# Compressed-attention score matmuls regrouped over PSUM banks, and the HGRN2 tree masks expanded on chip from packed constants

A Trainium2 kernel in Tile, reviewed for correctness before it was run.

## The reference

~~~python
import jax, jax.numpy as jnp
from jax import lax
import numpy as np
D_MODEL = 2048
BATCH = 1
SEQ = 256
DEPTH = 2
CONV_CH = D_MODEL // 2
CONV_WIDTH = 31
NSA_HEADS = 16
NSA_HEAD_DIM = 64
NSA_KV_GROUPS = 4
NSA_HPG = NSA_HEADS // NSA_KV_GROUPS
NSA_Q = NSA_HEADS * NSA_HEAD_DIM
NSA_KV = NSA_KV_GROUPS * NSA_HEAD_DIM
CMP_STRIDE = 16
CMP_BLOCK = 2 * CMP_STRIDE
CMP_HIDDEN = 256
SLC_BLOCK = 64
SLC_TOPK = 16
WINDOW = 512
Q_BLOCK = 128
FORCE_SCORE = 1.0e3
MIX_WIDTH = CONV_CH + NSA_Q
EVEN_SPLITS = (2 * CONV_CH, NSA_Q, NSA_KV, NSA_KV, NSA_KV, NSA_KV, NSA_KV, NSA_KV, 3 * NSA_HEADS)
EVEN_IN = 2 * CONV_CH + NSA_Q + 6 * NSA_KV + 3 * NSA_HEADS
HG_HEADS = 16
HG_DK = 128
HG_DV = D_MODEL // HG_HEADS
HG_CHUNK = 64
ODD_SPLITS = (HG_HEADS * HG_DK, HG_HEADS * HG_DK, HG_HEADS * HG_DV, HG_HEADS * HG_DV)
ODD_IN = 2 * HG_HEADS * HG_DK + 2 * HG_HEADS * HG_DV
FFN_HIDDEN = ((8 * D_MODEL // 3 + 255) // 256) * 256
N_EVEN = (DEPTH + 1) // 2
N_ODD = DEPTH // 2
EPS = 1e-6
TINY = 1e-30
kernel_name = "hybrid_conv_nsa_hgrn2_trunk"
def _split_cols(u, sizes):
    offs = np.cumsum(np.array(sizes))[:-1].tolist()
    return jnp.split(u, offs, axis=-1)
def rmsnorm(x, w):
    xf = x.astype(jnp.float32)
    y = xf * lax.rsqrt(jnp.mean(xf * xf, axis=-1, keepdims=True) + EPS)
    return (y * w.astype(jnp.float32)).astype(x.dtype)
def alibi_slopes(n_heads):
    return 2.0 ** (-8.0 * jnp.arange(1, n_heads + 1, dtype=jnp.float32) / n_heads)
def masked_softmax(s, mask):
    s = jnp.where(mask, s, -jnp.inf)
    m = jnp.max(s, axis=-1, keepdims=True)
    m = jnp.where(jnp.isfinite(m), m, 0.0)
    p = jnp.exp(s - m)
    return p / jnp.maximum(jnp.sum(p, axis=-1, keepdims=True), TINY)
def conformer_conv(u, conv_w, conv_b, ln_w, ln_b):
    a, g = jnp.split(u, 2, axis=-1)
    h = a * jax.nn.sigmoid(g)
    h = lax.conv_general_dilated(h, conv_w.astype(h.dtype), window_strides=(1,),
                                 padding=[(CONV_WIDTH - 1, 0)],
                                 dimension_numbers=('NWC', 'WIO', 'NWC'),
                                 feature_group_count=CONV_CH) + conv_b
    hf = h.astype(jnp.float32)
    mu = jnp.mean(hf, axis=-1, keepdims=True)
    var = jnp.mean(jnp.square(hf - mu), axis=-1, keepdims=True)
    hn = (hf - mu) * lax.rsqrt(var + EPS) * ln_w + ln_b
    return jax.nn.silu(hn).astype(u.dtype)
def compress_blocks(kv, pos, w1, b1, w2, b2):
    B, S, G, Dh = kv.shape
    halves = kv.reshape(B, S // CMP_STRIDE, CMP_STRIDE, G, Dh)
    blocks = jnp.concatenate([halves[:, :-1], halves[:, 1:]], axis=2)
    blocks = blocks + pos[None, None, :, None, :]
    flat = blocks.transpose(0, 1, 3, 2, 4).reshape(B, S // CMP_STRIDE - 1, G, CMP_BLOCK * Dh)
    return jax.nn.silu(flat @ w1 + b1) @ w2 + b2
def nsa_attention(q, k_cmp, v_cmp, k_slc, v_slc, k_win, v_win, gates):
    f32 = jnp.float32
    B, S = q.shape[:2]
    G, HPG, DH = NSA_KV_GROUPS, NSA_HPG, NSA_HEAD_DIM
    n_cmp = S // CMP_STRIDE - 1
    n_slc = S // SLC_BLOCK
    n_top = min(SLC_TOPK, n_slc)
    slopes = alibi_slopes(NSA_HEADS).reshape(G, HPG)
    q = q.astype(f32) * DH ** -0.5
    k_cmp = k_cmp.astype(f32)
    v_cmp = v_cmp.astype(f32)
    cmp_end = jnp.arange(n_cmp) * CMP_STRIDE + (CMP_BLOCK - 1)
    ci = jnp.arange(n_cmp)[:, None] * CMP_STRIDE
    sj = jnp.arange(n_slc)[None, :] * SLC_BLOCK
    overlap = ((ci < sj + SLC_BLOCK) & (ci + CMP_BLOCK > sj)).astype(f32)
    def to_blocks(t):
        return t.astype(f32).reshape(B, n_slc, SLC_BLOCK, G, DH).transpose(0, 3, 1, 2, 4).reshape(
            B, G, n_slc, SLC_BLOCK * DH)
    ks_blk, vs_blk = to_blocks(k_slc), to_blocks(v_slc)
    gather = jax.vmap(jax.vmap(lambda blk, ix: blk[ix]))
    pad = ((0, 0), (WINDOW, 0), (0, 0), (0, 0))
    kw_pad = jnp.pad(k_win.astype(f32), pad)
    vw_pad = jnp.pad(v_win.astype(f32), pad)
    nk = n_top * SLC_BLOCK
    def block(qb):
        t0 = qb * Q_BLOCK
        t = t0 + jnp.arange(Q_BLOCK)
        qblk = lax.dynamic_slice_in_dim(q, t0, Q_BLOCK, axis=1)
        gblk = lax.dynamic_slice_in_dim(gates, t0, Q_BLOCK, axis=1)
        dist = (t[:, None] - cmp_end[None, :]).astype(f32)
        s = jnp.einsum('bqghd,bngd->bghqn', qblk, k_cmp) - slopes[None, :, :, None, None] * dist
        p_cmp = masked_softmax(s, dist >= 0)
        o_cmp = jnp.einsum('bghqn,bngd->bqghd', p_cmp, v_cmp)
        imp = jnp.einsum('bgqn,nj->bgqj', jnp.sum(p_cmp, axis=2), overlap)
        cur = (t // SLC_BLOCK)[:, None]
        j = jnp.arange(n_slc)[None, :]
        forced = (j == 0) | (j == cur) | (j == cur - 1)
        imp = jnp.where(forced, FORCE_SCORE, jnp.where(j > cur, -1.0, imp))
        _, idx = lax.top_k(imp, n_top)
        flat_idx = idx.reshape(B, G, Q_BLOCK * n_top)
        k_sel = gather(ks_blk, flat_idx).reshape(B, G, Q_BLOCK, nk, DH)
        v_sel = gather(vs_blk, flat_idx).reshape(B, G, Q_BLOCK, nk, DH)
        pos = (idx[..., None] * SLC_BLOCK + jnp.arange(SLC_BLOCK)).reshape(B, G, Q_BLOCK, nk)
        dist = (t[None, None, :, None] - pos).astype(f32)
        s = jnp.einsum('bqghd,bgqmd->bghqm', qblk, k_sel) - slopes[None, :, :, None, None] * dist[:, :, None]
        p = masked_softmax(s, (dist >= 0)[:, :, None])
        o_slc = jnp.einsum('bghqm,bgqmd->bqghd', p, v_sel)
        kwin = lax.dynamic_slice_in_dim(kw_pad, t0, WINDOW + Q_BLOCK, axis=1)
        vwin = lax.dynamic_slice_in_dim(vw_pad, t0, WINDOW + Q_BLOCK, axis=1)
        kpos = t0 - WINDOW + jnp.arange(WINDOW + Q_BLOCK)
        dist = t[:, None] - kpos[None, :]
        mask = (dist >= 0) & (dist < WINDOW) & (kpos[None, :] >= 0)
        s = jnp.einsum('bqghd,bkgd->bghqk', qblk, kwin) - slopes[None, :, :, None, None] * dist.astype(f32)
        p = masked_softmax(s, mask)
        o_win = jnp.einsum('bghqk,bkgd->bqghd', p, vwin)
        o = (gblk[:, :, 0, :, :, None] * o_cmp + gblk[:, :, 1, :, :, None] * o_slc
             + gblk[:, :, 2, :, :, None] * o_win)
        return o.reshape(B, Q_BLOCK, NSA_Q)
    out = lax.map(block, jnp.arange(S // Q_BLOCK))
    return out.transpose(1, 0, 2, 3).reshape(B, S, NSA_Q)
def even_mixer(h, w_in, conv_w, conv_b, ln_w, ln_b, cmp_pos, cmp_w1, cmp_b1, cmp_w2, cmp_b2, w_out):
    B, S, _ = h.shape
    u = h @ w_in
    a_in, q, kc, vc, ks, vs, kw, vw, g = _split_cols(u, EVEN_SPLITS)
    a_out = conformer_conv(a_in, conv_w, conv_b, ln_w, ln_b)
    def kv(t):
        return t.reshape(B, S, NSA_KV_GROUPS, NSA_HEAD_DIM)
    k_cmp = compress_blocks(kv(kc), cmp_pos[0], cmp_w1[0], cmp_b1[0], cmp_w2[0], cmp_b2[0])
    v_cmp = compress_blocks(kv(vc), cmp_pos[1], cmp_w1[1], cmp_b1[1], cmp_w2[1], cmp_b2[1])
    gates = jax.nn.sigmoid(g.astype(jnp.float32)).reshape(B, S, 3, NSA_KV_GROUPS, NSA_HPG)
    b_out = nsa_attention(q.reshape(B, S, NSA_KV_GROUPS, NSA_HPG, NSA_HEAD_DIM), k_cmp, v_cmp,
                          kv(ks), kv(vs), kv(kw), kv(vw), gates).astype(h.dtype)
    return jnp.concatenate([a_out, b_out], axis=-1) @ w_out
def odd_mixer(h, w_in, lb, gnorm_w, w_out):
    f32 = jnp.float32
    B, S, _ = h.shape
    q, f_logit, i, g = _split_cols(h @ w_in, ODD_SPLITS)
    f = lb + (1.0 - lb) * jax.nn.sigmoid(f_logit.astype(f32))
    log_f = jnp.log(jnp.maximum(f, TINY))
    k = 1.0 - f
    n_chunk = S // HG_CHUNK
    def chunks(t, d):
        return t.astype(f32).reshape(B, n_chunk, HG_CHUNK, HG_HEADS, d).transpose(1, 0, 3, 2, 4)
    xs = (chunks(q, HG_DK), chunks(k, HG_DK), chunks(log_f, HG_DK), chunks(i, HG_DV))
    causal = jnp.tril(jnp.ones((HG_CHUNK, HG_CHUNK), dtype=bool))[:, :, None]
    def step(state, inp):
        qc, kc, gc, ic = inp
        Gc = jnp.cumsum(gc, axis=2)
        o_inter = jnp.einsum('bhtk,bhkv->bhtv', qc * jnp.exp(Gc), state)
        decay = jnp.exp(jnp.where(causal, Gc[:, :, :, None, :] - Gc[:, :, None, :, :], -jnp.inf))
        a = jnp.einsum('bhtk,bhsk,bhtsk->bhts', qc, kc, decay)
        o_intra = jnp.einsum('bhts,bhsv->bhtv', a, ic)
        g_last = Gc[:, :, -1, :]
        state = (jnp.exp(g_last)[..., None] * state
                 + jnp.einsum('bhsk,bhsv->bhkv', kc * jnp.exp(g_last[:, :, None, :] - Gc), ic))
        return state, o_inter + o_intra
    s0 = jnp.zeros((B, HG_HEADS, HG_DK, HG_DV), f32)
    _, o = lax.scan(step, s0, xs)
    o = o.transpose(1, 0, 3, 2, 4).reshape(B, S, HG_HEADS, HG_DV)
    o = o * lax.rsqrt(jnp.mean(o * o, axis=-1, keepdims=True) + EPS) * gnorm_w.astype(f32).reshape(HG_HEADS, HG_DV)
    o = (o.reshape(B, S, HG_HEADS * HG_DV) * jax.nn.silu(g.astype(f32))).astype(h.dtype)
    return o @ w_out
def swiglu(h, w_gu, w_down):
    a, b = jnp.split(h @ w_gu, 2, axis=-1)
    return (jax.nn.silu(a) * b) @ w_down
def setup_inputs(seed: int = 0) -> dict:
    key = jax.random.key(seed)
    ks = jax.random.split(key, 20)
    dh = NSA_HEAD_DIM
    def nrm(k, shape, scale):
        return jax.random.normal(k, shape, jnp.float32) * scale
    return {
        "x": nrm(ks[0], (BATCH, SEQ, D_MODEL), 1.0),
        "norm_w": 1.0 + nrm(ks[1], (DEPTH, 2, D_MODEL), 0.02),
        "final_norm_w": 1.0 + nrm(ks[2], (D_MODEL,), 0.02),
        "ev_w_in": nrm(ks[3], (N_EVEN, D_MODEL, EVEN_IN), D_MODEL ** -0.5),
        "ev_conv_w": nrm(ks[4], (N_EVEN, CONV_WIDTH, 1, CONV_CH), CONV_WIDTH ** -0.5),
        "ev_conv_b": nrm(ks[5], (N_EVEN, CONV_CH), 0.02),
        "ev_conv_ln_w": 1.0 + nrm(ks[6], (N_EVEN, CONV_CH), 0.02),
        "ev_conv_ln_b": nrm(ks[7], (N_EVEN, CONV_CH), 0.02),
        "ev_cmp_pos": nrm(ks[8], (N_EVEN, 2, CMP_BLOCK, dh), 0.1),
        "ev_cmp_w1": nrm(ks[9], (N_EVEN, 2, CMP_BLOCK * dh, CMP_HIDDEN), (CMP_BLOCK * dh) ** -0.5),
        "ev_cmp_b1": nrm(ks[10], (N_EVEN, 2, CMP_HIDDEN), 0.02),
        "ev_cmp_w2": nrm(ks[11], (N_EVEN, 2, CMP_HIDDEN, dh), CMP_HIDDEN ** -0.5),
        "ev_cmp_b2": nrm(ks[12], (N_EVEN, 2, dh), 0.02),
        "ev_w_out": nrm(ks[13], (N_EVEN, MIX_WIDTH, D_MODEL), MIX_WIDTH ** -0.5),
        "od_w_in": nrm(ks[14], (N_ODD, D_MODEL, ODD_IN), D_MODEL ** -0.5),
        "od_lb_gamma": nrm(ks[15], (DEPTH, HG_HEADS * HG_DK), 0.5),
        "od_gnorm_w": 1.0 + nrm(ks[16], (N_ODD, HG_HEADS * HG_DV), 0.02),
        "od_w_out": nrm(ks[17], (N_ODD, HG_HEADS * HG_DV, D_MODEL), (HG_HEADS * HG_DV) ** -0.5),
        "ffn_w_gu": nrm(ks[18], (DEPTH, D_MODEL, 2 * FFN_HIDDEN), D_MODEL ** -0.5),
        "ffn_w_down": nrm(ks[19], (DEPTH, FFN_HIDDEN, D_MODEL), FFN_HIDDEN ** -0.5),
    }
def reference(x, norm_w, final_norm_w, ev_w_in, ev_conv_w, ev_conv_b, ev_conv_ln_w, ev_conv_ln_b,
              ev_cmp_pos, ev_cmp_w1, ev_cmp_b1, ev_cmp_w2, ev_cmp_b2, ev_w_out,
              od_w_in, od_lb_gamma, od_gnorm_w, od_w_out, ffn_w_gu, ffn_w_down):
    lb_all = jnp.cumsum(jax.nn.softmax(od_lb_gamma.astype(jnp.float32), axis=0), axis=0)
    lb_all = lb_all - lb_all[0]
    for layer in range(DEPTH):
        h = rmsnorm(x, norm_w[layer, 0])
        if layer % 2 == 0:
            e = layer // 2
            x = x + even_mixer(h, ev_w_in[e], ev_conv_w[e], ev_conv_b[e], ev_conv_ln_w[e], ev_conv_ln_b[e],
                               ev_cmp_pos[e], ev_cmp_w1[e], ev_cmp_b1[e], ev_cmp_w2[e], ev_cmp_b2[e], ev_w_out[e])
        else:
            o = layer // 2
            x = x + odd_mixer(h, od_w_in[o], lb_all[layer], od_gnorm_w[o], od_w_out[o])
        h = rmsnorm(x, norm_w[layer, 1])
        x = x + swiglu(h, ffn_w_gu[layer], ffn_w_down[layer])
    return rmsnorm(x, final_norm_w)
_drawn_inputs = setup_inputs
def setup_inputs(seed=0):
    import zlib
    import numpy as np
    out = dict(_drawn_inputs(seed))
    spreads = {}
    factors = {'final_norm_w': 2.765,
     'ev_conv_ln_w': 3.846,
     'ev_conv_ln_b': 4.551,
     'ev_cmp_b1': 8.0,
     'ev_cmp_b2': 5.024,
     'od_gnorm_w': 6.31}
    for name, (base, spread) in spreads.items():
        noise = np.random.default_rng([zlib.crc32(name.encode()), seed]).standard_normal(out[name].shape)
        drawn = base * np.exp(spread * noise) if base else spread * noise
        out[name] = __import__('jax').numpy.asarray(drawn.astype(out[name].dtype))
    for name, factor in factors.items():
        out[name] = (out[name] * factor).astype(out[name].dtype)
    return out
~~~

## The kernel before

This version failed with a data race:

~~~text
PsumBankConflict: PSUM bank conflict (core 0): PE WRITE(mx_547_2707) and the earlier PE WRITE(mx_547_2707) both use PSUM bank 7, partitions 0-31, and nothing orders them: the earlier instruction is PE instruction #1199 and engine PE is only synchronized with PE instructions through #1169. PSUM collision: two Tensor Engine matmuls from different row tiles (stationary operands at SBUF partitions 0 and 64, tiling mode 64x128) write the same PSUM bank quadrant (partitions 0-127 and 0-127) without ordering. The PE array runs different row tiles of one tiling mode concurrently; on trn2 this is NRT error 1004 (PSUM_COLLISION) at 4 or more fp32 columns per matmul and silently wrong sums at 1-2 columns. Order the two with a semaphore wait, or put them on different banks. (neuron-cc's scheduler fences such pairs, in a pass concourse does not run; Tile serializes the accesses to each PSUM bank.)
Prior Instruction I-2719 :  PE Matmult wait:S[DVE_49]>=379 out=[dt.float32@mx_547_2707_set+48:[[512, 128], [1, 16]]] in=[dt.float32r@kcmp_321_1439_set:[[64, 64], [1, 16]], dt.float32r@mhl11_532_2658_set+256:[[512, 64], [1, 128]]] start_tensor_calc=False stop_tensor_calc=True tile_size=(64, 128) tile_position=(0, 0) 
[cut]
~~~

Parts that the change does not touch are left out, as marked.

~~~python
from contextlib import ExitStack
import numpy as np
import concourse.bacc as bacc
import concourse.bass as bass
import concourse.tile as tile
from concourse import mybir
from concourse.bass_utils import run_bass_kernel_spmd
F32 = mybir.dt.float32
F32R = mybir.dt.float32r
I32 = mybir.dt.int32
U8 = mybir.dt.uint8
AF = mybir.ActivationFunctionType
ALU = mybir.AluOpType
AX = mybir.AxisListType
S = 256
D = 2048
KD = 16
HID = 5632
SLABS = ((0, 16), (16, 14), (30, 14))
HEADS = 16
EPS = 1e-6
TINY = 1e-30
NEG = -1.0e30
LEVELS = (1, 2, 4, 8, 16, 32, 64)
SLOPES = [2.0 ** (-0.5 * (h + 1)) for h in range(HEADS)]
COLS_A = (("nw", 64), ("ident", 128))
COLS_B = (
    ("fnw", 16),
    ("convb", 8),
    ("lnw", 8),
    ("lnb", 8),
    ("gnorm", 16),
    ("b1", 4),
    ("gamma", 32),
    ("b2k", 1),
    ("pos", 32),
    ("convw", 248),
    ("b2v", 64),
    ("qscale", 8),
    ("slope", 16),
    ("w2k", 256),
    ("w2v", 128),
    ("T0", 128),
    ("T1", 256),
    ("Tc", 32),
    ("cmask", 32),
)
def _offsets(cols):
    out, at = {}, 0
    for name, n in cols:
        out[name] = (at, n)
        at += n
    return out, at
OFF_A, NA = _offsets(COLS_A)
OFF_B, NB = _offsets(COLS_B)
class Net:
    def __init__(self, ctx, tc, a):
        self.ctx, self.tc, self.nc, self.a = ctx, tc, tc.nc, a
        pool = lambda name, bufs=1, **kw: ctx.enter_context(tc.tile_pool(name=name, bufs=bufs, **kw))
        self.fix = pool("fix")
        self.act = pool("act")
        self.wp = pool("wp", 3)
        self.tp = pool("tp", 3)
        self.ps_acc = pool("ps_acc", 3, space=bass.MemoryType.PSUM)
        self.ps_mx = pool("ps_mx", 5, space=bass.MemoryType.PSUM)
        self.n = 0
    def nm(self, base):
        self.n += 1
        return f"{base}_{self.n}"
    def tile(self, pool, shape, tag, dtype=F32, bufs=None):
        return pool.tile(shape, dtype, tag=tag, name=self.nm(tag), bufs=bufs)
    def t256(self, tag, bufs=None):
        return self.tile(self.tp, [128, S], tag, bufs=bufs)
    def mx(self):
        return self.tile(self.ps_mx, [128, 512], "mx")
    def ca(self, name):
        o, n = OFF_A[name]
        return self.cst_a[:, o : o + n]
    def cb(self, name):
        o, n = OFF_B[name]
        return self.cst_b[:, o : o + n]
    def pair_tile(self, tag):
        return self.tile(self.act, [128, 2, S], tag, F32R, bufs=1)
    def split(self, dst, src, scale=None):
        nc = self.nc
        hi, lo = dst[:, 0, :], dst[:, 1, :]
        if scale is None:
            nc.scalar.activation(hi, src, AF.Copy)
            nc.vector.tensor_sub(lo, src, hi.bitcast(F32))
        else:
            nc.scalar.activation(hi, src, AF.Copy, scale=scale)
            nc.vector.scalar_tensor_tensor(lo, src, scale, hi.bitcast(F32), op0=ALU.mult, op1=ALU.subtract)
    def rsqrt(self, y, v, tag):
# ... lines 94 to 96 left out
        for _ in range(3):
            q = self.tile(self.tp, shape, tag + "q", bufs=2)
# ... lines 99 to 101 left out
    def inv_rms(self, sums, n):
        nc = self.nc
        ps = self.mx()
        for tb in range(2):
            nc.tensor.matmul(ps[:, tb : tb + 1], sums[:, tb * 128 : tb * 128 + 128], self.ones[:, 0:1], start=True, stop=True)
        v = self.tile(self.tp, [128, 2], "rs_v", bufs=2)
        nc.vector.tensor_scalar(v, ps[:, 0:2], 1.0 / n, EPS, op0=ALU.mult, op1=ALU.add)
        tok = self.tile(self.tp, [128, 2], "rs_tok", bufs=2)
        self.rsqrt(tok, v, "rs")
        diag = self.t256("rs_diag", bufs=1)
        for tb in range(2):
            nc.vector.tensor_scalar(
                diag[:, tb * 128 : tb * 128 + 128], self.ca("ident"), tok[:, tb : tb + 1], None, op0=ALU.mult
            )
        pb = self.mx()
        nc.tensor.matmul(pb[:, :S], self.ones, diag, start=True, stop=True)
        bc = self.t256("rs_bc", bufs=2)
        nc.scalar.copy(bc, pb[:, :S])
        return tok, bc
    def units(self, w, nkt, ncols):
# ... lines 122 to 125 left out
        while k < nkt:
            nr = min(per_raw, nkt - k)
            raw = self.tile(self.wp, [128, 2048], "raw")
# ... lines 129 to 131 left out
            while u < nr:
                nu = min(per, nr - u)
                hi = self.tile(self.wp, [128, 1024], "whi", F32R)
                lo = self.tile(self.wp, [128, 1024], "wlo", F32R)
# ... lines 136 to 144 left out
    def w_job(self, w, nkt, src, evac):
        nc = self.nc
        ps = [self.tile(self.ps_acc, [128, 512], "acc") for _ in range(2)]
        for k0, nu, hi, lo in self.units(w, nkt, 256):
            last = k0 + nu == nkt
            for nt in range(2):
                c = slice(nt * 128, nt * 128 + 128)
                for i in range(nu):
                    k = k0 + i
# ... lines 154 to 159 left out
                    if k == nkt - 1:
                        low()
                        high(True)
                    else:
                        high(False)
                        low()
# ... lines 166 to 168 left out
    def x_job(self, w, nkt, ncols, src, evac):
        nc = self.nc
        ps = [self.tile(self.ps_acc, [128, 512], "acc") for _ in range(2)]
        for k0, nu, hi, lo in self.units(w, nkt, ncols):
            last = k0 + nu == nkt
            for tb in range(2):
                t = slice(tb * 128, tb * 128 + 128)
                for i in range(nu):
                    k = k0 + i
# ... lines 178 to 204 left out
    def scaled(self, ps, tag="e_u", bufs=None):
        s = self.total(ps)
        u = self.t256(tag, bufs)
        self.nc.gpsimd.tensor_mul(u, s, self.bc)
        return u
    def add_residual(self, f, ps):
# ... lines 211 to 266 left out
    def even(self, xhl):
        nc, a = self.nc, self.a
        ep_ctx, cv_ctx, ns_ctx = ExitStack(), ExitStack(), ExitStack()
        ep = self.ep = ep_ctx.enter_context(self.tc.tile_pool(name="ep", bufs=1))
        cv = cv_ctx.enter_context(self.tc.tile_pool(name="cv", bufs=1))
        PAD = 30
        self.mhl = [None] * KD
        cin = [self.tile(cv, [128, PAD + S], f"cin{i}") for i in range(8)]
        cy = [self.tile(cv, [128, S], f"cy{i}") for i in range(8)]
# ... lines 276 to 319 left out
        def ln_steps():
            st = {}
            def ysum():
                st["s"] = s = self.tile(cv, [128, S], "l_s", bufs=1)
# ... lines 324 to 326 left out
            def mean():
                pm = self.mx()
                nc.tensor.matmul(pm[:, :S], self.mean1024, st["s"], start=True, stop=True)
                m = self.tile(cv, [128, S], "l_m", bufs=1)
                nc.scalar.copy(m, pm[:, :S])
                st["m"] = m
            def center(j):
                nc.vector.tensor_sub(cy[j], cy[j], st["m"])
                if j == 0:
                    st["q"] = q = self.tile(cv, [128, S], "l_q", bufs=1)
# ... lines 337 to 343 left out
            def out(j):
                h = self.tile(cv, [128, S], "l_h", bufs=2)
                nc.gpsimd.tensor_mul(h, cy[j], st["r"])
                z = self.tile(cv, [128, S], "l_z", bufs=2)
# ... lines 348 to 350 left out
                g = self.tile(cv, [128, S], "l_g", bufs=2)
# ... lines 352 to 364 left out
        def evac_c(kv):
            def f(nt, ps):
                if nt == 0:
                    kc[kv] = self.tile(self.act, [128, 2, S], f"mhl{2 * kv}", bufs=1)
# ... lines 369 to 372 left out
        kt = [[self.tile(ep, [128, 2, S], f"kt{P}{br}", F32R) for br in range(2)] for P in range(2)]
        vt = [self.tile(ep, [128, 512], f"vt{tb}") for tb in range(2)]
        gt = [self.tile(ep, [128, 48], f"gt{tb}") for tb in range(2)]
# ... lines 376 to 381 left out
        def evac_gate(tb, ps):
            nc.scalar.activation(gt[tb], ps[:, :48], AF.Sigmoid, scale=self.tok[:, tb : tb + 1])
        qs = {}
        def evac_q(P, i):
            def f(nt, ps):
                j = 2 * i + nt
                t = qs[P, j] = self.pair_tile(f"mhl{8 + 4 * P + j}")
                self.split(t, self.scaled(ps), self.cb("qscale")[:, P * 4 + j : P * 4 + j + 1])
            return f
        self.vbd = self.tile(ep, [128, 4, 4, 64], "vbd")
        nc.gpsimd.memset(self.vbd, 0.0)
        self.kcmp = self.tile(ep, [128, 2, 2, 16], "kcmp", F32R)
        conv3 = two(3, False, False)
# ... lines 395 to 408 left out
        ns = self.ns = ns_ctx.enter_context(self.tc.tile_pool(name="ns", bufs=2))
        o = [self.tile(ns, [128, 2, 512], f"o{P}", bufs=1) for P in range(2)]
        self.drive([(4, self.w_job(wi[14 + i], KD, xhl, evac_q(1, i))) for i in range(2)], self.nsa(0, qs, kt, vt, gt, o))
        wo = a["ev_out"]
        def evac_res(c, xhl2=None):
# ... lines 414 to 418 left out
        self.drive(
            [(2, self.w_job(wo[c, :, 0:8], 8, self.mhl[:8], evac_res(c))) for c in range(8)],
            self.nsa(1, qs, kt, vt, gt, o),
        )
        xhl2 = self.new_xhl()
# ... lines 424 to 428 left out
    def compress_steps(self, kv, kc):
        nc, ep, a = self.nc, self.ep, self.a
        st = {}
        def gather():
            t = kc[kv]
            u = self.tile(self.act, [128, 2, S], f"mhl{2 * kv + 1}", bufs=1)
            nc.scalar.dma_start(u[0:64], t[64:128])
            nc.scalar.dma_start(u[64:128], t[0:64])
            st["f"] = [self.tile(self.act, [128, 8, 2, 30], f"mhl{4 + 2 * kv + i}", bufs=1) for i in range(2)]
            pos = self.cb("pos")[:, kv * 16 : kv * 16 + 16]
            for par in range(2):
                r = slice(par * 64, par * 64 + 64)
                for gp in range(2):
                    src = t if par == gp else u
                    for j in range(0, KD, 8):
                        for nt in range(2):
                            base = src[r, nt, :]
                            v = base.rearrange("p (n j two) -> p j n two", j=8, two=2)[:, :, :, par]
                            b = v[:, :, 0:15] if j == 0 else v[:, :, 1:16]
                            nc.gpsimd.tensor_add(
                                st["f"][j // 8][r, :, gp, nt * 15 : nt * 15 + 15],
                                b,
                                pos[r, j : j + 8].unsqueeze(2).to_broadcast([64, 8, 15]),
                            )
        def first(r):
            raw = self.tile(self.wp, [128, 2048], "raw")
            rv = raw.rearrange("p (k n) -> p k n", k=8)
            nc.sync.dma_start(rv, a["cmp_w1"][kv, :, r * 8 : r * 8 + 8, :])
            if r == 0:
                st["ps"] = [self.mx(), self.mx()]
            for half in range(2):
                for i in range(8):
# ... lines 461 to 468 left out
        def hidden():
            st["h"] = h = self.tile(ep, [128, 2, 60], "chid", bufs=2)
            for half in range(2):
                b = self.cb("b1")[:, kv * 2 + half : kv * 2 + half + 1]
                z = self.tile(self.tp, [128, 60], "cz", bufs=2)
                g = self.tile(self.tp, [128, 60], "cg", bufs=2)
# ... lines 475 to 477 left out
        def keys():
            w2 = self.cb("w2k").rearrange("p (h n) -> p h n", h=2)
            b2 = self.cb("b2k")
            ps = self.mx()
            for half in range(2):
                nc.tensor.matmul(ps[:, :60], w2[:, half, :], st["h"][:, half, :], start=(half == 0), stop=(half == 1))
            kf = self.tile(ep, [128, 2, 16], "kcf")
            nc.vector.memset(kf, 0.0)
            for gp in range(2):
                r = slice(gp * 64, gp * 64 + 64)
                nc.vector.tensor_scalar(
                    kf[r, :, 0:15],
# ... lines 490 to 493 left out
                )
            hi, lo = self.kcmp[:, 0], self.kcmp[:, 1]
            nc.scalar.activation(hi, kf, AF.Copy)
            nc.vector.tensor_sub(lo, kf, hi.bitcast(F32))
        def values():
            w2 = self.cb("w2v").rearrange("p (h n) -> p h n", h=2)
            rep = [self.tile(self.act, [128, 4, 4, 32], f"mhl{4 + i}", bufs=1) for i in range(2)]
            for half in range(2):
                nc.gpsimd.memset(rep[half], 0.0)
                for g in range(4):
                    c = (g % 2) * 30 + (g // 2) * 15
                    nc.vector.tensor_copy(
                        rep[half][:, g, :, 0:15],
                        st["h"][:, half, c : c + 15].unsqueeze(1).to_broadcast([128, 4, 15]),
                    )
            ps = self.mx()
            for g in range(4):
                for half in range(2):
# ... lines 512 to 516 left out
                        stop=(half == 1),
                    )
            b2 = self.cb("b2v")
            for h in range(4):
                r = slice(h * 32, h * 32 + 32)
                nc.vector.tensor_add(
                    self.vbd[r, :, h, :],
                    ps[r, 0:256].rearrange("p (g d) -> p g d", g=4),
                    b2[r].unsqueeze(1).to_broadcast([32, 4, 64]),
                )
        return [gather, lambda: first(0), lambda: first(1), hidden, keys if kv == 0 else values]
    def nsa(self, P, qs, kt, vt, gt, o):
        nc = self.nc
        ident = self.ca("ident")
        out = []
        def three(ps, q, k, tb):
            t = slice(tb * 128, tb * 128 + 128)
            nc.tensor.matmul(ps, q[:, 0, t], k(0), start=True, stop=False)
            nc.tensor.matmul(ps, q[:, 0, t], k(1), start=False, stop=False)
            nc.tensor.matmul(ps, q[:, 1, t], k(0), start=False, stop=True)
        def cmp_soft():
            ps = self.mx()
            for tb in range(2):
                for half in range(2):
                    r = slice(half * 64, half * 64 + 64)
                    for j in range(4):
                        c = ((tb * 2 + half) * 4 + j) * 16
                        three(ps[:, c : c + 16], qs[P, j][r], lambda i, r=r: self.kcmp[r, i, P, :], tb)
            z = self.tile(self.ns, [128, 2, 8, 16], "cp_z", bufs=1)
            tc_ = self.cb("Tc").rearrange("p (b n) -> p b n", b=2).unsqueeze(2).to_broadcast([128, 2, 8, 16])
            nc.vector.tensor_add(z, ps[:, 0:256].rearrange("p (b h n) -> p b h n", b=2, h=8), tc_)
            sl = self.cb("slope")[:, 8 * P : 8 * P + 8]
            for tb in range(2):
                nc.vector.tensor_mul(z[:, tb], z[:, tb], sl.unsqueeze(2).to_broadcast([128, 8, 16]))
            zz = z.rearrange("p b h n -> p (b h) n")
            m = self.tile(self.ns, [128, 16], "cp_m", bufs=1)
            nc.vector.tensor_reduce(out=m, in_=zz, op=ALU.max, axis=AX.X)
            nc.vector.tensor_sub(zz, zz, m.unsqueeze(2).to_broadcast([128, 16, 16]))
            nc.scalar.activation(zz, zz, AF.Exp)
            pp = self.tile(self.ns, [128, 16, 32], "cp_p", bufs=1)
            nc.gpsimd.memset(pp, 0.0)
            cm = self.cb("cmask").rearrange("p (b n) -> p b n", b=2)
            for tb in range(2):
                nc.vector.tensor_mul(
                    pp[:, tb * 8 : tb * 8 + 8, 0:16], z[:, tb], cm[:, tb].unsqueeze(1).to_broadcast([128, 8, 16])
                )
            sm = self.tile(self.ns, [128, 2, 8], "cp_s", bufs=1)
            smf = sm.rearrange("p b h -> p (b h)")
            nc.vector.tensor_reduce(out=smf, in_=pp[:, :, 0:16], op=ALU.add, axis=AX.X)
            nc.vector.tensor_scalar(smf, smf, TINY, None, op0=ALU.max)
            nc.vector.reciprocal(smf, smf)
            for tb in range(2):
                nc.vector.tensor_mul(sm[:, tb], sm[:, tb], gt[tb][:, 8 * P : 8 * P + 8])
            pt = self.mx()
            for i in range(4):
                nc.tensor.transpose(
                    pt[:, i * 128 : i * 128 + 128], pp[:, i * 4 : i * 4 + 4].rearrange("p h n -> p (h n)"), ident
                )
            pts = self.tile(self.ns, [128, 512], "cp_t", bufs=1)
            nc.scalar.copy(pts, pt)
            for tb in range(2):
                po = self.mx()
                for half in range(2):
                    i = tb * 2 + half
# ... lines 581 to 587 left out
                nc.vector.tensor_mul(
                    o[P][:, tb].rearrange("p (h d) -> p h d", h=8),
                    po.rearrange("p (h d) -> p h d", h=8),
                    sm[:, tb].unsqueeze(2).to_broadcast([128, 8, 64]),
                )
        out.append(cmp_soft)
        def head(half, j):
            st = {}
            h = 8 * P + half * 4 + j
            r = slice(half * 64, half * 64 + 64)
            q = qs[P, j][r]
            def scores():
                z = st["z"] = self.tile(self.ns, [128, 768], "a_z", bufs=2)
                nm = self.tile(self.ns, [128, 4], "a_n", bufs=2)
                sm = st["sm"] = self.tile(self.ns, [128, 2, 2], "a_s", bufs=2)
                for tb in range(2):
                    n = 128 * (tb + 1)
                    ps = self.mx()
                    for br in range(2):
                        three(ps[:, br * n : br * n + n], q, lambda i, br=br: kt[P][br][r, i, 0:n], tb)
                    for br in range(2):
                        c = tb * 256 + br * n
                        zz = z[:, c : c + n]
                        i = tb * 2 + br
                        nc.vector.tensor_tensor_reduce(
                            out=zz,
                            in0=ps[:, br * n : br * n + n],
                            in1=self.cb("T1" if tb else "T0"),
                            scale=-SLOPES[h],
                            scalar=3.0e38,
# ... lines 618 to 624 left out
            def turn():
                z = st["z"]
                p1 = self.mx()
                for i in range(4):
                    nc.tensor.transpose(p1[:, i * 128 : i * 128 + 128], z[:, 256 + i * 128 : 384 + i * 128], ident)
                p0 = self.mx()
                for i in range(2):
                    nc.tensor.transpose(p0[:, i * 128 : i * 128 + 128], z[:, i * 128 : i * 128 + 128], ident)
                pt = st["pt"] = self.tile(self.ns, [128, 768], "a_t", bufs=2)
                nc.scalar.copy(pt[:, 256:768], p1)
                nc.vector.tensor_copy(pt[:, 0:256], p0[:, 0:256])
            def values():
                pt, sm = st["pt"], st["sm"]
                g = 2 * P + half
                po = self.mx()
                for tb in range(2):
                    for br in range(2):
                        i = (tb * 2 + br) * 64
                        v = slice(br * 256 + g * 64, br * 256 + g * 64 + 64)
                        for sb in range(tb + 1):
                            c = 256 + br * 256 + sb * 128 if tb else br * 128
                            nc.tensor.matmul(
                                po[:, i : i + 64], pt[:, c : c + 128], vt[sb][:, v], start=(sb == 0), stop=(sb == tb)
# ... lines 648 to 654 left out
                t = self.tile(self.ns, [128, 2, 2, 64], "a_o", bufs=2)
                nc.vector.tensor_mul(
                    t.rearrange("p a b d -> p (a b) d"),
                    po[:, 0:256].rearrange("p (c d) -> p c d", c=4),
                    smf.unsqueeze(2).to_broadcast([128, 4, 64]),
                )
                c = (half * 4 + j) * 64
                for br in range(2):
                    ov = o[P][:, :, c : c + 64]
                    nc.gpsimd.tensor_add(ov, ov, t[:, :, br, :])
            return [scores, turn, values]
        for half in range(2):
            for j in range(4):
                out.extend(head(half, j))
        def finish(i):
            pt = self.mx()
            for ii in range(2):
                for tb in range(2):
                    c = ii * 256 + tb * 128
                    k = (i * 2 + ii) * 128
                    nc.tensor.transpose(pt[:, c : c + 128], o[P][:, tb, k : k + 128], ident)
            for ii in range(2):
                k = 8 + 4 * P + 2 * i + ii
                self.mhl[k] = self.pair_tile(f"mhl{k}")
                self.split(self.mhl[k], pt[:, ii * 256 : ii * 256 + 256])
        out.extend([lambda: finish(0), lambda: finish(1)])
        return out
    def lower_bound(self):
        nc = self.nc
        g = self.cb("gamma").rearrange("p (l n) -> p l n", l=2)
        m = self.tile(self.tp, [128, 16], "lb_m", bufs=1)
        nc.vector.tensor_max(m, g[:, 0], g[:, 1])
        e = self.tile(self.tp, [128, 2, 16], "lb_e", bufs=1)
        for i in range(2):
            nc.vector.tensor_sub(e[:, i], g[:, i], m)
        nc.scalar.activation(e, e, AF.Exp)
        nc.vector.tensor_add(m, e[:, 0], e[:, 1])
        nc.vector.reciprocal(m, m)
        for i in range(2):
            nc.vector.tensor_mul(e[:, i], e[:, i], m)
        self.lb = self.tile(self.fix, [128, 16], "lb")
        self.omlb = self.tile(self.fix, [128, 16], "omlb")
        nc.vector.tensor_add(self.lb, e[:, 0], e[:, 1])
        nc.vector.tensor_sub(self.lb, self.lb, e[:, 0])
        nc.vector.tensor_scalar(self.omlb, self.lb, -1.0, 1.0, op0=ALU.mult, op1=ALU.add)
    def odd(self, xhl):
        nc, a = self.nc, self.a
        op_ctx = ExitStack()
        op = op_ctx.enter_context(self.tc.tile_pool(name="op", bufs=2))
        mhl = [None] * KD
        hmask = self.tile(op, [128, 8 * 512], "hmask", U8, bufs=1)
        nc.scalar.dma_start(hmask, a["hmask"])
        ident = self.ca("ident")
        G = [dict() for _ in range(4)]
        def evac_f(g, i):
            def f(nt, ps):
                hh = 2 * i + nt
                if hh == 0:
                    G[g]["T"] = self.tile(op, [128, 1024], "T1", bufs=3)
                    G[g]["K"] = self.tile(op, [128, 1024], "K")
                c = slice(hh * S, hh * S + S)
                h = 4 * g + hh
                u = self.scaled(ps)
                s = self.t256("f_g", bufs=4)
                nc.scalar.activation(s, u, AF.Sigmoid)
                nc.vector.tensor_scalar(
                    s, s, self.omlb[:, h : h + 1], self.lb[:, h : h + 1], op0=ALU.mult, op1=ALU.add
                )
                nc.vector.tensor_scalar(G[g]["T"][:, c], s, TINY, None, op0=ALU.max)
                nc.vector.tensor_scalar(G[g]["K"][:, c], s, -1.0, 1.0, op0=ALU.mult, op1=ALU.add)
            return f
        def evac_q(g, i):
            def f(nt, ps):
                hh = 2 * i + nt
                if hh == 0:
                    G[g]["Q"] = self.tile(op, [128, 1024], "Q")
                s = self.total(ps)
                nc.gpsimd.tensor_mul(G[g]["Q"][:, hh * S : hh * S + S], s, self.bc)
            return f
        def evac_x(g, key, fn):
            def f(tb, ps):
                if tb == 0:
                    k = 4 * g + (0 if key == "i" else 2)
                    G[g][key] = [self.tile(self.act, [128, 512], f"mhl{k + i}", bufs=1) for i in range(2)]
                nc.scalar.activation(G[g][key][tb], ps, fn, scale=self.tok[:, tb : tb + 1])
            return f
        def jobs(g, what):
            out = []
            for w in what:
                if w in "fq":
                    ev = evac_f if w == "f" else evac_q
                    base = (0 if w == "f" else 8) + 2 * g
                    out += [(4, self.w_job(a["od_fq"][base + i], KD, xhl, ev(g, i))) for i in range(2)]
                else:
                    fn = AF.Copy if w == "i" else AF.Silu
                    base = (0 if w == "i" else 4) + g
                    out.append((8, self.x_job(a["od_ig"][base], KD, 512, xhl, evac_x(g, w, fn))))
            return out
        def mask(i):
            return hmask[:, i * 512 : i * 512 + 512]
        def tree(g):
            st = G[g]
            def start():
                Q, K, T = st["Q"], st["K"], st["T"]
                st["A"] = A = self.tile(op, [128, 4, 2, 128], "A", bufs=1)
                nc.gpsimd.memset(A, 0.0)
                for hp in range(2):
                    ps = self.mx()
                    for i in range(4):
                        c = slice(hp * 512 + i * 128, hp * 512 + i * 128 + 128)
                        nc.tensor.matmul(ps[:, i * 128 : i * 128 + 128], K[:, c], Q[:, c], start=True, stop=True)
                    nc.vector.copy_predicated(
# ... lines 767 to 769 left out
            def level(n):
                l = LEVELS[n]
                Q, K, T, A = st["Q"], st["K"], st["T"], st["A"]
                ps = self.mx()
                for i in range(8):
                    c = slice(i * 128, i * 128 + 128)
                    up = Q[:, c].rearrange("p (b two l) -> p b two l", two=2, l=l)[:, :, 1, :]
                    nc.tensor.matmul(
# ... lines 778 to 790 left out
                Kv = K.rearrange("p (b two l) -> p b two l", two=2, l=l)[:, :, 0, :]
                nc.vector.tensor_mul(Qv, Qv, Tv[:, :, 0].unsqueeze(2).to_broadcast([128, nb, l]))
                nc.gpsimd.tensor_mul(Kv, Kv, Tv[:, :, 1].unsqueeze(2).to_broadcast([128, nb, l]))
                if l < 64:
                    T2 = self.tile(op, [128, nb], f"T{2 * l}", bufs=1)
                    nc.gpsimd.tensor_mul(T2, Tv[:, :, 0], Tv[:, :, 1])
                    st["T"] = T2
            def cross():
                Q, K = st["Q"], st["K"]
                ps = self.mx()
                for h in range(4):
                    nc.tensor.matmul(
# ... lines 803 to 808 left out
                st["X"] = X = self.tile(op, [128, 512], "X", bufs=1)
                nc.scalar.copy(X, ps)
            return [start] + [lambda n=n: level(n) for n in range(7)] + [cross]
        def output(g):
            st = G[g]
            def mix():
                A, X, iv = st["A"], st["X"], st["i"]
                st["o"] = o = self.tile(op, [128, 2, 512], "T1", bufs=3)
                ss = st["ss"] = self.tile(op, [128, 8], "ss")
                for tb in range(2):
                    ps = self.mx()
                    for h in range(4):
                        c = slice(h * 128, h * 128 + 128)
                        nc.tensor.matmul(ps[:, c], A[:, h, tb, :], iv[tb][:, c], start=True, stop=(tb == 0))
                        if tb == 1:
                            nc.tensor.matmul(ps[:, c], X[:, c], iv[0][:, c], start=False, stop=True)
                    nc.vector.tensor_copy(o[:, tb], ps)
                    sq = self.tile(op, [128, 512], "o_sq", bufs=1)
# ... lines 827 to 834 left out
                st["r"] = r = self.tile(op, [128, 8], "rr")
                self.rsqrt(r, ss, "or")
            def gate(tb):
                o, r, gv = st["o"], st["r"], st["g"]
                ov = o[:, tb].rearrange("p (h d) -> p h d", h=4)
                nc.gpsimd.tensor_mul(o[:, tb], o[:, tb], gv[tb])
                nc.vector.tensor_mul(ov, ov, r[:, tb * 4 : tb * 4 + 4].unsqueeze(2).to_broadcast([128, 4, 128]))
            def turn(hp):
                pt = self.mx()
                for ii in range(2):
                    for tb in range(2):
                        c = ii * 256 + tb * 128
                        k = (hp * 2 + ii) * 128
                        nc.tensor.transpose(pt[:, c : c + 128], st["o"][:, tb, k : k + 128], ident)
                for ii in range(2):
                    h = 4 * g + 2 * hp + ii
                    mhl[h] = self.pair_tile(f"mhl{h}")
                    self.split(mhl[h], pt[:, ii * 256 : ii * 256 + 256], self.cb("gnorm")[:, h : h + 1])
            return [mix], [lambda: gate(0), lambda: gate(1), lambda: turn(0), lambda: turn(1)]
        O = [output(g) for g in range(4)]
        self.drive(jobs(0, "fqig"))
# ... lines 856 to 873 left out
    def run(self):
        nc, a = self.nc, self.a
        self.cst_a = self.tile(self.fix, [128, NA], "cst_a")
        self.cst_b = self.tile(self.fix, [128, NB], "cst_b")
        nc.scalar.dma_start(self.cst_a, a["cst_a"])
        xq = [self.tile(self.fix, [128, 4, S], f"x{i}") for i in range(4)]
# ... lines 880 to 882 left out
        self.ones = self.tile(self.fix, [128, 128], "ones")
        nc.vector.memset(self.ones, 1.0)
        self.mean1024 = self.tile(self.fix, [128, 128], "mean1024")
# ... lines 886 to 893 left out
        nxt = self.new_xhl()
        self.ffn(a["gu0"], a["dn0"], xhl, lambda f: self.norm_tile(f, self.nw(2), nxt))
        self.norm_done()
        xhl = self.odd(nxt)
        def last(f):
            self.norm_tile(f, None, None)
            x = self.x[f]
            nc.scalar.activation(x, x, AF.Copy, scale=self.cb("fnw")[:, f : f + 1])
        self.ffn(a["gu1"], a["dn1"], xhl, last)
        self.norm_done()
        for f in range(KD):
            x = self.x[f]
            eng = nc.gpsimd if f % 3 == 2 else nc.vector
            eng.tensor_mul(x, x, self.bc)
            if f % 4 == 3:
                nc.sync.dma_start(a["out"][:, f - 3 : f + 1, :], xq[f // 4])
def _chunks(w, ncols):
    k, n = w.shape
    return np.ascontiguousarray(w.reshape(k // 128, 128, n // ncols, ncols).transpose(2, 1, 0, 3))
def _cols(v):
    return np.asarray(v).reshape(-1, 128).T
def _constants():
    f = np.float32
    t = np.arange(128)[:, None]
    s = np.arange(256)[None, :]
    c = {"ident": np.eye(128)}
    c["T0"] = np.where(s[:, :128] <= t, (s[:, :128] - t).astype(f), f(NEG))
    c["T1"] = np.where(s <= t + 128, (s - t - 128).astype(f), f(NEG))
    n = np.arange(16)[None, None, :]
    tt = (t + np.arange(2)[None, :] * 128)[:, :, None]
    ok = (tt >= 16 * n + 31) & (n < 15)
    c["Tc"] = np.where(ok, (16 * n + 31 - tt).astype(f), f(NEG)).reshape(128, 32)
    c["cmask"] = ok.astype(f).reshape(128, 32)
    qs = np.zeros((128, 8))
    for P in range(2):
        for j in range(4):
            qs[:64, P * 4 + j] = 0.125 / SLOPES[8 * P + j]
            qs[64:, P * 4 + j] = 0.125 / SLOPES[8 * P + 4 + j]
    c["qscale"] = qs
    c["slope"] = np.broadcast_to(np.array(SLOPES)[None], (128, 16))
    hm = np.zeros((128, 8, 512), np.uint8)
    sidx = np.arange(128)[:, None]
    for i, l in enumerate(LEVELS):
        up = np.array([x for x in range(128) if (x // l) % 2 == 1])[None, :]
        m = (up // (2 * l) == sidx // (2 * l)) & ((sidx // l) % 2 == 0)
        hm[:, i] = np.tile(m.astype(np.uint8), (1, 8))
    hm[:, 7] = np.tile(np.eye(128, dtype=np.uint8), (1, 4))
    return c, hm.reshape(128, 4096)
def kernel(**inputs):
    i = {k: np.asarray(v) for k, v in inputs.items()}
    f = np.float32
    con, hmask = _constants()
    arr = {"x": np.ascontiguousarray(i["x"][0].T.reshape(KD, 128, S).transpose(1, 0, 2))}
    w = i["ev_w_in"][0]
    gate, kv = w[:, 1024:2048], w[:, 3072:]
    parts = []
    for c in range(4):
        parts += [gate[:, c * 256 : c * 256 + 256], w[:, c * 256 : c * 256 + 256]]
    kc, vc, ks, vs, kw, vw = (kv[:, j * 256 : j * 256 + 256] for j in range(6))
    parts += [kc, vc, ks, kw]
    q = w[:, 2048:3072].reshape(D, 16, 64)
    order = [8 * P + 4 * half + j for P in range(2) for j in range(4) for half in range(2)]
    parts.append(q[:, order].reshape(D, 1024))
    arr["ev_in"] = _chunks(np.concatenate(parts, 1), 256)
    arr["ev_v"] = _chunks(np.concatenate([vs, vw], 1), 512)[0]
    arr["ev_gate"] = _chunks(w[:, 4608:4656], 48)[0]
    arr["ev_out"] = _chunks(i["ev_w_out"][0], 256)
    w1 = i["ev_cmp_w1"][0]
    arr["cmp_w1"] = np.ascontiguousarray(w1.reshape(2, KD, 128, 256).transpose(0, 2, 1, 3))
    w = i["od_w_in"][0]
    arr["od_fq"] = _chunks(np.concatenate([w[:, 2048:4096], w[:, 0:2048]], 1), 256)
    arr["od_ig"] = _chunks(w[:, 4096:8192], 512)
    arr["od_out"] = _chunks(i["od_w_out"][0], 256)
    for l in range(2):
        w = i["ffn_w_gu"][l].reshape(D, 2, HID // 256, 256).transpose(0, 2, 1, 3).reshape(D, 2 * HID)
        arr[f"gu{l}"] = _chunks(w, 256)
        for s, (h0, nh) in enumerate(SLABS):
            arr[f"dn{l}_{s}"] = _chunks(i["ffn_w_down"][l][h0 * 128 : (h0 + nh) * 128], 256)
    c = dict(con)
    c["nw"] = _cols(i["norm_w"])
    c["fnw"] = _cols(i["final_norm_w"])
    c["convb"], c["lnw"], c["lnb"] = (_cols(i[n]) for n in ("ev_conv_b", "ev_conv_ln_w", "ev_conv_ln_b"))
    c["gnorm"] = _cols(i["od_gnorm_w"])
    c["b1"] = _cols(i["ev_cmp_b1"])
    c["gamma"] = _cols(i["od_lb_gamma"])
    b2 = i["ev_cmp_b2"][0]
    c["b2k"] = np.concatenate([b2[0], b2[0]])[:, None]
    c["b2v"] = np.broadcast_to(b2[1][None], (128, 64))
    c["pos"] = i["ev_cmp_pos"][0].reshape(2, 16, 128).transpose(2, 0, 1).reshape(128, 32)
    c["convw"] = i["ev_conv_w"][0, :, 0, :].reshape(31, 8, 128).transpose(2, 1, 0).reshape(128, 248)
    w2 = i["ev_cmp_w2"][0].reshape(2, 2, 128, 64).transpose(0, 2, 1, 3)
    c["w2k"] = np.concatenate([w2[0], w2[0]], 2).reshape(128, 256)
    c["w2v"] = w2[1].reshape(128, 128)
    arr["cst_a"] = np.ascontiguousarray(np.concatenate([c[n] for n, _ in COLS_A], 1), f)
    arr["cst_b"] = np.ascontiguousarray(np.concatenate([c[n] for n, _ in COLS_B], 1), f)
    arr["hmask"] = hmask
    nc = bacc.Bacc("TRN2", target_bir_lowering=False, num_devices=1)
    a = {n: nc.dram_tensor(f"in_{n}", v.shape, mybir.dt.from_np(v.dtype), kind="ExternalInput").ap() for n, v in arr.items()}
    for l in range(2):
        a[f"dn{l}"] = [a[f"dn{l}_{s}"] for s in range(len(SLABS))]
    a["out"] = nc.dram_tensor("out", [128, KD, S], F32, kind="ExternalOutput").ap()
    with tile.TileContext(nc) as tc:
        with ExitStack() as ctx:
            Net(ctx, tc, a).run()
    r = run_bass_kernel_spmd(nc, [{f"in_{n}": v for n, v in arr.items()}], core_ids=[0])
    out = np.asarray(r.results[0]["out"])
    return np.ascontiguousarray(out.transpose(2, 1, 0).reshape(1, S, D))
~~~

## The change

The compressed-branch scores now use one PSUM tile per 64-partition half, so matmuls from the two row tiles of the PE array never share a bank. Each half is then added with the distance table into its four heads of `z`, and the softmax continues as before. The 4096-byte uint8 mask input is replaced by 448 fp32 columns in the constant block. GpSimd broadcasts and casts those columns, plus the identity, into the same `hmask` tile at the start of the odd layer.

~~~diff
--- before.py
+++ after.py
@@ -43,8 +43,9 @@
     ("T0", 128),
     ("T1", 256),
     ("Tc", 32),
     ("cmask", 32),
+    ("hmask", 448),
 )
 def _offsets(cols):
     out, at = {}, 0
     for name, n in cols:
@@ -534,18 +535,21 @@
             nc.tensor.matmul(ps, q[:, 0, t], k(0), start=True, stop=False)
             nc.tensor.matmul(ps, q[:, 0, t], k(1), start=False, stop=False)
             nc.tensor.matmul(ps, q[:, 1, t], k(0), start=False, stop=True)
         def cmp_soft():
-            ps = self.mx()
-            for tb in range(2):
-                for half in range(2):
-                    r = slice(half * 64, half * 64 + 64)
+            ps = [self.mx(), self.mx()]
+            for half in range(2):
+                r = slice(half * 64, half * 64 + 64)
+                for tb in range(2):
                     for j in range(4):
-                        c = ((tb * 2 + half) * 4 + j) * 16
-                        three(ps[:, c : c + 16], qs[P, j][r], lambda i, r=r: self.kcmp[r, i, P, :], tb)
+                        c = (tb * 4 + j) * 16
+                        three(ps[half][:, c : c + 16], qs[P, j][r], lambda i, r=r: self.kcmp[r, i, P, :], tb)
             z = self.tile(self.ns, [128, 2, 8, 16], "cp_z", bufs=1)
-            tc_ = self.cb("Tc").rearrange("p (b n) -> p b n", b=2).unsqueeze(2).to_broadcast([128, 2, 8, 16])
-            nc.vector.tensor_add(z, ps[:, 0:256].rearrange("p (b h n) -> p b h n", b=2, h=8), tc_)
+            tc_ = self.cb("Tc").rearrange("p (b n) -> p b n", b=2).unsqueeze(2).to_broadcast([128, 2, 4, 16])
+            for half in range(2):
+                nc.vector.tensor_add(
+                    z[:, :, half * 4 : half * 4 + 4], ps[half][:, 0:128].rearrange("p (b h n) -> p b h n", b=2, h=4), tc_
+                )
             sl = self.cb("slope")[:, 8 * P : 8 * P + 8]
             for tb in range(2):
                 nc.vector.tensor_mul(z[:, tb], z[:, tb], sl.unsqueeze(2).to_broadcast([128, 8, 16]))
             zz = z.rearrange("p b h n -> p (b h) n")
@@ -701,11 +705,16 @@
         nc, a = self.nc, self.a
         op_ctx = ExitStack()
         op = op_ctx.enter_context(self.tc.tile_pool(name="op", bufs=2))
         mhl = [None] * KD
+        ident = self.ca("ident")
         hmask = self.tile(op, [128, 8 * 512], "hmask", U8, bufs=1)
-        nc.scalar.dma_start(hmask, a["hmask"])
-        ident = self.ca("ident")
+        for i in range(8):
+            m = ident.unsqueeze(1) if i == 7 else self.cb("hmask")[:, i * 64 : i * 64 + 64].unsqueeze(1)
+            n = 4 if i == 7 else 8
+            nc.gpsimd.tensor_copy(
+                hmask[:, i * 512 : i * 512 + 512].rearrange("p (r t) -> p r t", r=n), m.to_broadcast([128, n, 512 // n])
+            )
         G = [dict() for _ in range(4)]
         def evac_f(g, i):
             def f(nt, ps):
                 hh = 2 * i + nt
@@ -930,20 +939,20 @@
             qs[:64, P * 4 + j] = 0.125 / SLOPES[8 * P + j]
             qs[64:, P * 4 + j] = 0.125 / SLOPES[8 * P + 4 + j]
     c["qscale"] = qs
     c["slope"] = np.broadcast_to(np.array(SLOPES)[None], (128, 16))
-    hm = np.zeros((128, 8, 512), np.uint8)
+    hm = np.zeros((128, 7, 64), f)
     sidx = np.arange(128)[:, None]
     for i, l in enumerate(LEVELS):
         up = np.array([x for x in range(128) if (x // l) % 2 == 1])[None, :]
         m = (up // (2 * l) == sidx // (2 * l)) & ((sidx // l) % 2 == 0)
-        hm[:, i] = np.tile(m.astype(np.uint8), (1, 8))
-    hm[:, 7] = np.tile(np.eye(128, dtype=np.uint8), (1, 4))
-    return c, hm.reshape(128, 4096)
+        hm[:, i] = m.astype(f)
+    c["hmask"] = hm.reshape(128, 448)
+    return c
 def kernel(**inputs):
     i = {k: np.asarray(v) for k, v in inputs.items()}
     f = np.float32
-    con, hmask = _constants()
+    con = _constants()
     arr = {"x": np.ascontiguousarray(i["x"][0].T.reshape(KD, 128, S).transpose(1, 0, 2))}
     w = i["ev_w_in"][0]
     gate, kv = w[:, 1024:2048], w[:, 3072:]
     parts = []
@@ -985,9 +994,8 @@
     c["w2k"] = np.concatenate([w2[0], w2[0]], 2).reshape(128, 256)
     c["w2v"] = w2[1].reshape(128, 128)
     arr["cst_a"] = np.ascontiguousarray(np.concatenate([c[n] for n, _ in COLS_A], 1), f)
     arr["cst_b"] = np.ascontiguousarray(np.concatenate([c[n] for n, _ in COLS_B], 1), f)
-    arr["hmask"] = hmask
     nc = bacc.Bacc("TRN2", target_bir_lowering=False, num_devices=1)
     a = {n: nc.dram_tensor(f"in_{n}", v.shape, mybir.dt.from_np(v.dtype), kind="ExternalInput").ap() for n, v in arr.items()}
     for l in range(2):
         a[f"dn{l}"] = [a[f"dn{l}_{s}"] for s in range(len(SLABS))]
~~~

## The check

The check is the build for the chip, then a run in the instruction-level simulator with its race detector on. The run must end, and the outputs must be finite and agree with the reference within bounds. The ways it can end:

A. it passes
B. a data race: two accesses to the same memory (SBUF, PSUM or DRAM) that nothing orders, a PSUM bank conflict among them
C. a semaphore race: a wait that different increments can meet, or an increment or clear that is not ordered with a wait and can change what the wait sees
D. deadlock or hang: instructions wait on each other for ever, whether the build finds the cycle, the simulator stops, or the run times out
E. NaN or inf turns up in an output or on the way
F. wrong values: finite, but they differ from the reference by more than the check allows
G. a read of memory that was never written or still holds another tile's data, or an access out of bounds
H. the build refuses the kernel: no space, an operand or instruction that the hardware rules do not allow, or a check of the builder such as low-precision accumulation
I. the chip stops the program with an error

## The review, before the run

**Row tiles and banks in `cmp_soft`.** The old code put both halves into one `ps`. The stationary operands `qs[P, j][r]` start at partition 0 or 64, and nothing made the second row tile wait for the first. The Trainium skill's PSUM page says such writes to one bank and quadrant collide.

The new code writes `ps[half][:, c : c + 16]`. Each `mx` tile is `[128, 512]` fp32, a whole 2 KiB bank, so half 0 and half 1 are on different banks. Within one bank all 24 matmuls (2 tb × 4 j × 3) come from a single row tile and run in program order.

**Accumulation groups.** `three` closes each group before the next opens. The groups use disjoint 16-column ranges, `c = (tb * 4 + j) * 16`, covering 0..127. A later `start=True` clears bits over the bank but keeps finished data. Safe.

**Other 64-row matmuls.** `head` also slices `q = qs[P, j][r]`, but each `scores` call has a fixed `half` and takes a fresh `ps` per `tb`. When a bank returns to a head of the other half, the slot release orders it: the vector read waits for PE, and the new matmul waits for that read. The visible transposes and value products use all 128 partitions. Some matmul operands sit in omitted lines, so a second collision there cannot be fully excluded.

**PSUM slots.** The pools hold 3 + 5 = 8 banks. `cmp_soft` now holds two `mx` slots where it held one. Both are freed by the two `tensor_add`s, which need no later tile. `pt` and the two `po` tiles follow. No cycle.

**Indexing.** The old column was `((tb*2+half)*4+j)*16`, viewed as (b, h = half*4+j, n). The new view `"p (b h n) -> p b h n", b=2, h=4` is added into `z[:, :, half * 4 : half * 4 + 4]`, which is the same mapping. `tc_` is `[128, 2, 4, 16]` with step 0 over heads. The two adds fill all of `z`, and each has only one PSUM input.

**Initialisation.** Column 15 of `kcmp` comes from `nc.vector.memset(kf, 0.0)`. Fully masked rows end as exp(0) × cmask 0, with the sum clamped to `TINY`. They give finite zeros.

**`hmask` layout.** The old rows were `np.tile(m, (1, 8))`, eight copies of 64 columns, and four copies of the identity. The new view `"p (r t) -> p r t"` with r = 8, t = 64, or r = 4, t = 128, reproduces both. Values are 0.0 and 1.0, so the cast to uint8 is exact. `hm` is `(128, 7, 64)`, and `reshape(128, 448)` matches `("hmask", 448)` and the slice `i * 64`. `_constants` returns only `c`, the caller was updated, and no shown line still uses `a["hmask"]`.

**`hmask` ordering.** GpSimd writes the tile and `copy_predicated` reads it. Tile tracks that edge and the reuse of memory from the closed pools. GpSimd touches no PSUM here.

**SBUF space.** This place deserves the least trust. `cst_b` grows from 1293 to 1741 columns, +1792 bytes per partition for the whole kernel, while the 4096-byte `hmask` tile stays. A rough count, partly over omitted lines:

- `fix` about 25 KB
- `act` about 65 KB, assuming sixteen 2 KiB `xhl` tiles
- `wp` 49 KB
- `tp` perhaps 20 to 25 KB
- `op` about 45 KB, with `ep`+`cv` and `ep`+`ns` similar

That is about 204 to 210 KB against 208 KiB (213 KB). It is tight, but it appears to fit.

**Not yet exercised.** The earlier run stopped in the first `cmp_soft`, so that run shows nothing about the heads, the odd layer and the second FFN. Their visible indexing holds: `z` is filled over 0..767, `po` over 0..255, and the `mhl` slots are reused after the last q read. With 4 blocks and top-k 4, selection is plain causal attention. A 512 window over 256 tokens is also plain causal.

A 0.69, B 0.08, C 0.01, D 0.02, E 0.02, F 0.08, G 0.02, H 0.07, I 0.01

Forecast: A

## The result

The version passed the check.

## Why

**What the failing run fixes.** Its prior instruction writes `mx_547_2707_set+48` with stationary operand `mhl11_532_2658_set+256`.

- By `mhl{8 + 4 * P + j}`, `mhl11` is P = 0, j = 3.
- The old column formula `((tb * 2 + half) * 4 + j) * 16` gives 48 for tb = 0, half = 0, j = 3.
- Offset 256 and `stop_tensor_calc=True` mark the third matmul of `three`.

So it is the last half-0 matmul before the old loop moves to half 1 at column 64. The tool names operands at SBUF partitions 0 and 64 on bank 7, with nothing ordering the two.

**The repair.** `ps = [self.mx(), self.mx()]` takes two tiles of 512 fp32 columns, one full bank each. `three(ps[half][:, c : c + 16], ...)` picks the bank by the same `half` that picks the partitions in `r`. Each bank then receives 24 matmuls (2 tb, 4 j, 3 each) from one row tile. The two row tiles may overlap in time without sharing a bank. Indexing by `tb`, or naming one tile twice, would have put both halves back into one bank. Swapping the loop order alone would still have left a half-0 to half-1 step in the shared bank. None of these three variants is run.

**Accumulation.** Each `three` starts and stops its group before the next one begins, at columns 0 to 127 in steps of 16. A start in the same bank clears written-bits, not finished sums. Interleaving the three terms of two columns would have lost partial sums.

**Layout of `z`.** Columns now count (b, four heads, n) per half. The add goes to `z[:, :, half * 4 : half * 4 + 4]`, so head = half*4 + j as before, matching `slope`, `gt` and the later `o[P]` order. The old eight-head view of one tile would have read columns 128 to 255, which nothing writes now.

**Bank reuse.** In `head`, `half` is fixed per call. A slot that passes to the other half goes through the vector read of the scores first, and Tile makes the next PE write wait for it. The passing run covers these heads, which the earlier run never reached.

**Masks.** Each level has 64 columns copied eight times, and the identity 128 columns copied four times. Both fill the 512-column rows that `mask(i)` slices. The source values are 0.0 and 1.0. Using r = 4 for the levels would not fit 64-column sources. Tile orders the GpSimd copies before `copy_predicated`. The output comparison passed with these masks in use.

**Space.** `cst_b` grows by 448 columns, 1792 bytes per partition, and the build accepted it. The remaining margin is not shown.

**Not settled.** The bank split and the mask change arrive together. The failing run ended in the first `cmp_soft`, so it says nothing about the old mask input or about whether the odd layer was already right. A version with only the bank split is not run. How closely the output agrees is not shown.

## On a chip

The simulator's race detector accepts the two row tiles on separate banks, and the Trainium skill's PSUM page describes each bank as a separate memory, so no collision is expected from this place on a chip. The actual overlap in time, the float32r products and the GpSimd fp32-to-uint8 copy have no chip run shown.

## The review in hindsight

The forecast was right. The deciding step was counting the writers of each new bank: "all 24 matmuls (2 tb × 4 j × 3) come from a single row tile". It then asked where else 64-row operands occur and closed `head` with its fixed `half` and the vector read that frees the slot.

The mapping check on `z` and the two mask layouts were also worked from the lines and hold.

The space estimate ended at 204 to 210 KB against 213 KB. It could not decide the matter from the lines given, and the review marked it as the least trusted place. The build settled it.

The review located the earlier stop as "the first `cmp_soft`" without showing the step. The count is short: `mhl11` is P = 0, j = 3, and column 48 is tb = 0, half = 0.

## What to carry to other kernels

When matmuls of one tiling mode contract over 64 partitions starting at 0 and at 64, they come from different row tiles of the PE array, and program order on one engine does not keep them apart. List, for each PSUM bank quadrant, the start partitions of every stationary operand that writes it, and give each row tile of one tiling mode its own bank, or put a wait or an explicit drain between them. Disjoint columns in the bank do not help. After such a split, recheck the column formula, every rearranged view that reads the tiles, and the slot count of the pool.
